# A change to a kernel

A Trainium2 kernel in Tile. Each change is traced through the code before it is run; then its result is given, and at the end why.

## The inputs

From the reference program:

~~~python
D_MODEL = 1024
BATCH = 1
SEQ = 1024
DEPTH = 1
N_META = 16
BLOCK = 128
PAD = BLOCK - N_META
WINDOW = 128
A_HEADS = 8
A_KV_HEADS = 2
A_HEAD_DIM = 64
B_HEADS = 8
B_HEAD_DIM = 64
B_Q_RANK = 256
B_KV_RANK = 128
IDX_HEADS = 4
IDX_DIM = 64
TOPK_MAX = 256
N_BUCKETS = 32
MAX_DISTANCE = 128
TOTAL_HEADS = A_HEADS + B_HEADS
D_FF = -(-8 * D_MODEL // (3 * 256)) * 256
EPS = 1e-6
NEG = -1e30
IN_WIDTHS = (A_HEADS * A_HEAD_DIM, A_KV_HEADS * A_HEAD_DIM, A_KV_HEADS * A_HEAD_DIM,
             B_Q_RANK, B_KV_RANK, IDX_HEADS * IDX_DIM, IDX_DIM, IDX_HEADS, 2 * D_MODEL)
IN_SPLITS = tuple(sum(IN_WIDTHS[:i + 1]) for i in range(len(IN_WIDTHS) - 1))
D_IN = sum(IN_WIDTHS)
kernel_name = "hybrid_gated_swa_sink_dsa_mla_block"
_drawn_inputs = setup_inputs
def setup_inputs(seed: int = 0) -> dict:
    key = jax.random.key(seed)
    ks = jax.random.split(key, 24)
    f32 = jnp.float32
    def dense(k, shape, fan_in):
        return jax.random.normal(k, shape, f32) * (fan_in ** -0.5)
    def gain(k, shape):
        return 1.0 + 0.05 * jax.random.normal(k, shape, f32)
    return {
        "x": jax.random.normal(ks[0], (BATCH, SEQ, D_MODEL), f32),
        "meta_tokens": jax.random.normal(ks[1], (N_META, D_MODEL), f32),
        "attn_norm_g": gain(ks[2], (DEPTH, D_MODEL)),
        "w_in": dense(ks[3], (DEPTH, D_MODEL, D_IN), D_MODEL),
        "b_gates": 0.02 * jax.random.normal(ks[4], (DEPTH, 2 * D_MODEL), f32),
        "q_norm_g": gain(ks[5], (DEPTH, B_Q_RANK)),
        "kv_norm_g": gain(ks[6], (DEPTH, B_KV_RANK)),
        "w_uq": dense(ks[7], (DEPTH, B_Q_RANK, B_HEADS * B_HEAD_DIM), B_Q_RANK),
        "w_uk": dense(ks[8], (DEPTH, B_KV_RANK, B_HEADS, B_HEAD_DIM), B_KV_RANK),
        "w_uv": dense(ks[9], (DEPTH, B_KV_RANK, B_HEADS, B_HEAD_DIM), B_KV_RANK),
        "idx_k_ln_g": gain(ks[10], (DEPTH, IDX_DIM)),
        "idx_k_ln_b": 0.02 * jax.random.normal(ks[11], (DEPTH, IDX_DIM), f32),
        "sinks": 0.5 * jax.random.normal(ks[12], (DEPTH, A_HEADS), f32),
        "rel_bias": 0.2 * jax.random.normal(ks[13], (N_BUCKETS, TOTAL_HEADS), f32),
        "w_branch_a": dense(ks[14], (DEPTH, A_HEADS * A_HEAD_DIM, D_MODEL), A_HEADS * A_HEAD_DIM),
        "w_branch_b": dense(ks[15], (DEPTH, B_HEADS * B_HEAD_DIM, D_MODEL), B_HEADS * B_HEAD_DIM),
        "w_out": dense(ks[16], (DEPTH, D_MODEL, D_MODEL), D_MODEL),
        "ffn_norm_g": gain(ks[17], (DEPTH, D_MODEL)),
        "w_ffn_gate": dense(ks[18], (DEPTH, D_MODEL, D_FF), D_MODEL),
        "w_ffn_up": dense(ks[19], (DEPTH, D_MODEL, D_FF), D_MODEL),
        "w_ffn_down": dense(ks[20], (DEPTH, D_FF, D_MODEL), D_FF),
        "final_norm_g": gain(ks[21], (D_MODEL,)),
    }
def setup_inputs(seed=0):
    import zlib
    import numpy as np
    out = dict(_drawn_inputs(seed))
    spreads = {}
    factors = {'attn_norm_g': 3.31,
     'b_gates': 8.0,
     'q_norm_g': 8.0,
     'kv_norm_g': 7.14,
     'idx_k_ln_g': 5.895,
     'idx_k_ln_b': 8.0,
     'sinks': 64.0,
     'rel_bias': 2.898,
     'ffn_norm_g': 6.502}
    for name, (base, spread) in spreads.items():
        noise = np.random.default_rng([zlib.crc32(name.encode()), seed]).standard_normal(out[name].shape)
        drawn = base * np.exp(spread * noise) if base else spread * noise
        out[name] = jnp.asarray(drawn.astype(out[name].dtype))
    for name, factor in factors.items():
        out[name] = (out[name] * factor).astype(out[name].dtype)
    return out
~~~

## The kernel

This version passes the check below. Parts that the changes do not touch are left out, as marked.

~~~python
from contextlib import ExitStack, nullcontext
import numpy as np
import concourse.bass as bass
from concourse import mybir
from concourse.masks import make_identity
F32 = mybir.dt.float32
F32R = mybir.dt.float32r
BF = mybir.dt.bfloat16
I32 = mybir.dt.int32
U16 = mybir.dt.uint16
AF = mybir.ActivationFunctionType
ALU = mybir.AluOpType
AX = mybir.AxisListType
PSUM = bass.MemoryType.PSUM
DRAM = bass.MemoryType.DRAM
P = 128
D = 1024
KC = D // P
T = 1024
NB = T // P
NM = 16
C = NM + T
FF = 2816
NF = FF // P
# ... lines 25 to 33 left out
WINOGRAD = {"m1": ("11", "11", None, ((0, 0, ALU.add),)), "m2": ("12", "21", None, ((0, 0, ALU.add),)),
# ... lines 35 to 39 left out
NTH = 5
# ... lines 41 to 53 left out
ONP = (("p", 2), ("dp", 1), ("dp", 1), ("dp", 1), ("p", 2), ("p", 2), ("p", 2), ("p", 2))
WA = dict(tag="wa", unit=512, bufs=4)
ORDER = [(0, 1, 2, 3)] + [(3, 2, 1, 0)] * 2 + [(0, 1, 3, 2)]
# ... lines 57 to 73 left out
def block_kernel(tc, nc, I, out):
    es = ExitStack()
    with es:
        dr = es.enter_context(tc.tile_pool(name="dr", bufs=1, space=DRAM))
        const = es.enter_context(tc.tile_pool(name="const", bufs=1))
        Program(tc, nc, I, out, dr, const).run()
class Program:
    def __init__(self, tc, nc, I, out, dr, const):
        self.tc, self.nc, self.I, self.out, self.dr, self.const = tc, nc, I, out, dr, const
        self.ps_es = ExitStack()
        self.tensor_insts = []
        self.turn = False
    def psum(self, mm, sp, tp, pv, gp=0):
        self.ps_es.close()
        for name, n in (("mm", mm), ("sp", sp), ("tp", tp), ("pv", pv), ("gp", gp)):
            if n:
                pool = self.ps_es.enter_context(self.tc.tile_pool(name=name, bufs=n, space=PSUM, reuse_waits="tile"))
                setattr(self, name, pool)
    def pool(self, name, bufs=1, side=None):
        return self.tc.tile_pool(name=name, bufs=bufs, side=side, reuse_waits="tile")
    def split(self, ps, hi, lo, scale=None, lo_pool=False):
        nc = self.nc
        if scale is None:
            nc.scalar.copy(hi, ps)
        else:
            nc.scalar.activation(hi, ps, AF.Copy, scale=scale)
        if lo_pool:
            nc.gpsimd.tensor_sub(lo, ps, hi.bitcast(F32))
        elif scale is None:
            nc.vector.tensor_sub(lo, ps, hi.bitcast(F32))
        else:
            nc.vector.scalar_tensor_tensor(lo, ps, scale, hi.bitcast(F32), op0=ALU.mult, op1=ALU.subtract)
# ... lines 106 to 129 left out
    def weights(self, pool, src, tag="w", unit=UNIT, raw_bufs=2, bufs=None, lo_dve=False, size=None, raw_pool=None):
# ... lines 131 to 133 left out
        p, kc = srcs[0].shape[:2]
# ... lines 135 to 137 left out
        for k0 in range(0, kc, per):
            kn = min(per, kc - k0)
            t = []
            for nm, dt, bf in zip(tags, (F32R, F32R, F32), (bufs, bufs, raw_bufs)):
                tl = (raw_pool if raw_pool and dt == F32 else pool).tile([p, size or unit], dt, name=nm, tag=nm, bufs=bf)
# ... lines 143 to 151 left out
    def matmul(self, *args, **kw):
        mm = self.nc.tensor.matmul(*args, **kw)
        self.tensor_insts.append(mm.ins)
        return mm
    def transpose(self, *args):
        mm = self.nc.tensor.transpose(*args)
        self.tensor_insts.append(mm.ins)
        return mm
    def mm3(self, ps, terms, after=None, start=True, stop=True, **kw):
        n = len(terms)
        for i, (lh, ll, rh, rl) in enumerate(terms):
            for k, (a, b) in enumerate(((lh, rh), (lh, rl), (ll, rh))):
                first = next(after) if after else None
                with self.tc.issue_after(first) if first else nullcontext():
                    mm = self.matmul(ps, a, b, start=start and i + k == 0, stop=stop and i == n - 1 and k == 2, **kw)
        return mm.ins
# ... lines 168 to 174 left out
        for _ in range(3):
# ... lines 176 to 184 left out
    def setup(self, tmp):
        nc, I, const = self.nc, self.I, self.const
# ... lines 187 to 195 left out
        raw = tmp.tile([rows, P], F32, name="vraw")
# ... lines 197 to 207 left out
        pt = self.tp.tile([P, 512], F32, name="tp", tag="tp")
# ... lines 209 to 219 left out
        pt = self.tp.tile([P, 512], F32, name="tp", tag="tp")
        nc.tensor.transpose(pt[:, :2], self.ln, self.ident[:2, :2])
        nc.vector.tensor_copy(self.lnT, pt[:, :2])
    def bias_tables(self, tmp):
        nc, I = self.nc, self.I
# ... lines 225 to 236 left out
    def load_bias(self, dst, k, h=0):
        src = self.bias_dram[k][:, :, :]
        skew = bass.AP(tensor=src.tensor, offset=src.offset + 127 + NT * h, ap=[[8 * NT - 1, P], [NT, dst.shape[1]], [1, 256]])
        self.nc.sync.dma_start(dst, skew)
    def phase1(self):
        nc, I = self.nc, self.I
# ... lines 243 to 249 left out
        self.ob_dram, self.ya_dram, self.gate_dram = [
            [[self.dr.tile([P, 512], F32, name=f"{nm}_dram{h}{c}") for c in range(n)] for h in range(2)]
# ... lines 252 to 262 left out
        self.xh = [[self.xhp.tile([P, 512], F32R, name=nm, tag=nm, bufs=8) for nm in ("oh", "ol")] for _ in range(KC)]
# ... lines 264 to 302 left out
    def load_x(self, xp):
        nc, I = self.nc, self.I
# ... lines 305 to 313 left out
    def load_index_weights(self):
        nc, src = self.nc, self.win(1152, 324)
# ... lines 316 to 323 left out
    def norm_x(self, xp):
        nc, I = self.nc, self.I
# ... lines 326 to 332 left out
        for half in range(2):
            blocks = list(range(4 * half, 4 * half + 4)) + ([NB] if half == 0 else [])
            ss = st[half]
# ... lines 336 to 358 left out
                pt = self.tp.tile([P, 512], F32, name="tp", tag="tp")
# ... lines 360 to 367 left out
    def x_parts(self, k, c):
        first = NM + 512
# ... lines 370 to 377 left out
    def indexer(self, ip):
        nc, I = self.nc, self.I
# ... lines 380 to 388 left out
            ps = self.mm.tile([P, 512], F32, name="ps", tag="ps")
# ... lines 390 to 399 left out
            pt = self.tp.tile([P, 512], F32, name="tp", tag="tp")
# ... lines 401 to 404 left out
        NBP = NB + 1
# ... lines 406 to 421 left out
            pt = self.tp.tile([P, 512], F32, name="tp", tag="tp")
# ... lines 423 to 430 left out
        ring = ((self.sp, "s"), (self.tp, "tp"), (self.mm, "ps"), (self.sp, "s"), (self.tp, "tp"), (self.mm, "ps"),
                (self.pv, "pv"))
        for j in range(1, NB):
            W = width(j)
            iqt = iqts[j]
            for h in range(4):
                r = wk.tile([P, C], F32, name="relu", tag="relu", bufs=2)
                for at, n in pieces(W):
                    pp, tg = ring[self.alt % len(ring)]
# ... lines 440 to 461 left out
    def proj_tokens(self, lp):
        nc = self.nc
        NBP = NB + 1
# ... lines 465 to 467 left out
        ss = lp.tile([P, 2 * NBP], F32, name="ssq")
        nc.vector.memset(ss, 1.0)
        for part in range(2):
# ... lines 471 to 473 left out
            for b in list(range(NB)) + ([NB] if part else []):
# ... lines 475 to 477 left out
                src = ps[:n, 256 - n0:256]
# ... lines 479 to 486 left out
    def latents(self, lp):
        nc, raw = self.nc, self.lraw
# ... lines 489 to 491 left out
        for bs in ([NB], [0, 1, 2, 3], [4, 5, 6, 7]):
# ... lines 493 to 498 left out
            for c in range(c0, 3):
                pt = self.tp.tile([P, 512], F32, name="tp", tag="tp")
# ... lines 501 to 503 left out
                dst = self.ck if c == 2 else [t[:, c] for t in self.qn]
# ... lines 505 to 509 left out
    def stored(self, lp, ps, dst, scale=None):
# ... lines 511 to 517 left out
    def sparse_inputs(self, lp):
        I, ck, qn = self.I, self.ck, self.qn
# ... lines 520 to 541 left out
    def feature_cols(self, ps, w, wcols, lo, n, after=None):
# ... lines 543 to 562 left out
    def window_setup(self, ap):
        nc = self.nc
        NBP = NB + 1
# ... lines 566 to 571 left out
        raw = ap.tile([P, NBP * P], F32, name="kraw", tag="kraw", bufs=1).rearrange("p (b h d) -> p b h d", b=NBP, h=2)
        for n, bs in ((P, slice(0, NB)), (NM, slice(NB, NBP))):
            nc.sync.dma_start(raw[:n, bs].rearrange("p b h d -> p b (h d)"), self.wv_dram[:n, bs])
            nc.scalar.copy(va[:n, bs, :, 0, :], raw[:n, bs])
# ... lines 576 to 582 left out
    def stacked(self, pool, dst, src):
        nc = self.nc
        raw = pool.tile([P, (NB + 1) * P], F32, name="kraw", tag="kraw", bufs=1)[:, :C]
        self.doubled(raw, src)
        nc.scalar.copy(dst, raw)
        nc.vector.tensor_sub(dst[64:], raw[64:], dst[64:].bitcast(F32))
    def window_queries(self, g, u):
        nc, ap = self.nc, self.ap
        raw = ap.tile([P, 4, 256], F32, name="qraw", tag="qraw", bufs=1)
        for m in range(2):
            src = self.wq_dram[2 * g + m][u // 2][:, 256 * (u % 2):256 * (u % 2) + 256]
            self.doubled(raw[:, 2 * m:2 * m + 2], src.rearrange("(e d) q -> d e q", e=2))
        hi, lo = ap.tile([P, 4, 256], F32R, name="qhi", tag="qhi", bufs=2), self.qlo_a[u % 2]
        nc.scalar.copy(hi, raw)
        nc.gpsimd.tensor_sub(lo[:64], raw[:64], hi[:64].bitcast(F32))
        return hi, lo
    def window_block(self, g, b, accp):
# ... lines 600 to 603 left out
        qc = slice(P * (b % 2), P * (b % 2) + P)
# ... lines 605 to 607 left out
        nm = ap.tile([P, 4], F32, name="nma", tag="nma", bufs=3)
        for hp in range(2):
            ps = self.sp.tile([P, 512], F32, name="s", tag="s")
            for e in range(2):
                h = 2 * hp + e
# ... lines 613 to 615 left out
                nc.vector.tensor_tensor_reduce(out=pr[:, h, :W], in0=s, in1=self.bt_a[:, 4 * g + h, 256 - W:], scale=-1.0,
                                               scalar=self.nsink[:, 4 * g + h:4 * g + h + 1], op0=ALU.add, op1=ALU.min,
                                               accum_out=nm[:, h:h + 1])
        es = ap.tile([P, 4], F32, name="esa", tag="esa", bufs=3)
        su = ap.tile([P, 4], F32, name="sua", tag="sua", bufs=3)
        nc.vector.tensor_add(es, self.sink[:, 4 * g:4 * g + 4], nm)
        nc.scalar.activation(es, es, AF.Exp)
        for h in range(4):
            nc.scalar.activation(pr[:, h, :W], pr[:, h, :W], AF.Exp, bias=nm[:, h:h + 1], scale=-1.0, accum_out=su[:, h:h + 1])
# ... lines 625 to 630 left out
        for i, (blk, at, n) in enumerate(tiles):
            pt = self.tp.tile([P, 512], F32, name="tp", tag="tp")
# ... lines 633 to 638 left out
            self.split(pt[:n], t[0][:n], t[1][:n])
# ... lines 640 to 645 left out
    def merge_heads(self, acc, o):
        nc = self.nc
        a = acc.rearrange("p (c e) q -> p c e q", e=2)
        for e in range(2):
            d = o[64 * e:64 * e + 64]
            nc.scalar.copy(d, a[64:, :, e, :])
            nc.vector.tensor_add(d, a[:64, :, e, :], d)
    def select_topk(self, ap):
# ... lines 654 to 662 left out
        def count(op, at, src, out=cnt):
            for j in rows:
                nc.vector.tensor_scalar(self.mask[j], src[j], at[:, j - 1:j], None, op0=op, op1=ALU.add, accum_out=out[:, j - 1:j])
# ... lines 666 to 674 left out
        for j in rows:
            half = self.mask[j].bitcast(U16)
            src = self.scores[j].bitcast(U16).rearrange("p (n e) -> p n e", e=2)[:, :, 0]
            nc.gpsimd.tensor_scalar(half, src, sign[:, j - 1:j], base[:, j - 1:j], op0=ALU.mult, op1=ALU.add)
# ... lines 679 to 702 left out
    def gates(self, *cuts):
# ... lines 704 to 707 left out
        marks = iter(marks)
        for c in range(16):
            w = self.gate_weights(c) if c else self.gate_w
            for half in range(2 if c < 16 - LATE else 1):
                self.gate(c, half, w, marks, 2 * c + half >= MMG)
    def gate(self, c, half, w, marks, both=False):
        nc = self.nc
        b0 = self.col["b_gates"]
        self.turn = not self.turn
        pool, tag = (self.mm, "ps") if both and self.turn else (self.gp, "gps")
        ps = pool.tile([P, 512], F32, name=tag, tag=tag)
        self.feature_cols(ps, w, slice(0, P), NM + 512 * half, 512, marks)
        t = self.wg.tile([P, 512], F32, name="gt", tag="gt", bufs=2)
        nc.scalar.activation(t, ps, AF.Tanh, scale=0.5, bias=self.vec[:, b0 + c:b0 + c + 1])
        nc.gpsimd.tensor_scalar(t, t, 0.5, 0.5, op0=ALU.mult, op1=ALU.add)
        nc.sync.dma_start(self.gate_dram[half][c], t)
    def phase_b(self):
        nc, I = self.nc, self.I
        self.psum(0, *BP, 1, 1)
        self.marks = []
        with self.pool("kv", side="right") as kvp, self.pool("slb", side="right") as wp:
# ... lines 729 to 731 left out
            first = self.queries(wp, 0, ORDER[0][0], qlo[0])
# ... lines 733 to 740 left out
            for pr in range(4):
                kb, vb = kv
                bt = wp.tile([P, 2, 256], F32, name="bt_b", tag="bt_b", bufs=2)
                self.load_bias(bt, 1, 2 * pr)
                for i, sb in enumerate(ORDER[pr]):
                    q = self.queries(wp, pr, sb, qlo[i % 2]) if pr + i else first
                    self.sparse_block(wp, pr, sb, q, kb, vb, pm, bt)
# ... lines 748 to 752 left out
            self.branch_b(0, self.wg, iter([self.marks[min(len(self.marks) - 1, int(len(self.marks) * a))] for a in at]))
        self.mask_es.close()
    def keys_values(self, kvp, pr):
# ... lines 756 to 760 left out
        raw = kvp.tile([P, NB, 2, 64], F32, name="vraw", tag="vraw", bufs=1)
        wc = slice(P * pr, P * pr + P)
        nc.sync.dma_start(raw.rearrange("p b h d -> p b (h d)"), self.bv_dram[:, :NB, wc])
        nc.scalar.copy(vb[:, :, :, 0, :], raw)
        nc.vector.tensor_sub(vb[:, :, :, 1, :], raw, vb[:, :, :, 0, :].bitcast(F32))
        raw = kvp.tile([64, 64], F32, name="mraw", tag="mraw", bufs=1)
        for e in range(2):
            r = slice(32 * e, 32 * e + NM)
            nc.sync.dma_start(raw[r], self.bv_dram[:NM, NB, P * pr + 64 * e:P * pr + 64 * e + 64])
            v = self.vm[pr % 2][r, e]
            nc.scalar.copy(v[:, :64], raw[r])
            nc.gpsimd.tensor_sub(v[:, 64:], raw[r], v[:, :64].bitcast(F32))
        return kb, vb
    def queries(self, wp, pr, sb, lo):
        nc = self.nc
        raw = wp.tile([P, 2, 256], F32, name="qraw", tag="qraw", bufs=2)
        src = self.bq_dram[pr][sb // 2][:, 256 * (sb % 2):256 * (sb % 2) + 256]
        self.doubled(raw, src.rearrange("(e d) q -> d e q", e=2))
        hi = wp.tile([P, 2, 256], F32R, name="qhi", tag="qhi", bufs=2)
        nc.scalar.copy(hi, raw)
        nc.vector.tensor_sub(lo[:64], raw[:64], hi[:64].bitcast(F32))
        return hi, lo
    def sparse_block(self, wp, pr, sb, q, kb, vb, pm, bt):
# ... lines 784 to 788 left out
        for e in range(2):
            for par in range(2):
                p = prs[par, e] = wp.tile([P, C], F32, name="pb", tag="pb", bufs=NPB)
                self.softmax_row(wp, 2 * sb + par, q, e, P * par, kb, bt, p,
                                 pmq[:, par, 32 * e:32 * e + NM], rs[:, par, e:e + 1])
        self.weighted_values(wp, pr, sb, prs, pmq, rs, vb, pm)
    def softmax_row(self, wp, j, q, h, qc, kb, bt, p, pmq, rs):
# ... lines 796 to 800 left out
        nc.gpsimd.tensor_add(near[:, 256 - nw:], bt[:, h, 256 - nw:], self.mask[j][:, W - nw:])
        init = -LOW
        for at, n in pieces(W):
            ps = self.sp.tile([P, 512], F32, name="s", tag="s")
# ... lines 805 to 807 left out
            for lo, hi, add in ((0, far, self.mask[j][:, at:at + far]), (max(far, 0), n, near[:, 256 - nw:])):
                if hi > lo:
                    nc.vector.tensor_tensor_reduce(out=p[:, at + lo:at + hi], in0=ps[:, lo:hi], in1=add, scale=-1.0, scalar=init,
                                                   op0=ALU.add, op1=ALU.min, accum_out=st[:, 0:1])
                    init = st[:, 0:1]
        nc.scalar.activation(p[:, :W], p[:, :W], AF.Exp, bias=st[:, 0:1], scale=-1.0, accum_out=rs)
        nc.gpsimd.tensor_scalar(pmq, p[:, :NM], 1.0, 1.0, op0=ALU.mult, op1=ALU.mult)
    def weighted_values(self, bp2, pr, sb, prs, pmq, rs, vb, pm):
# ... lines 816 to 821 left out
        nc.gpsimd.tensor_scalar(rb, rs.unsqueeze(3).to_broadcast([P, 2, 2, 64]), 1.0, 1.0, op0=ALU.mult, op1=ALU.mult)
        pt = self.tp.tile([P, 512], F32, name="tp", tag="tp")
# ... lines 824 to 826 left out
        self.split(pt[:64, :256], pmt[0][:64], pmt[1][:64])
        rt = bp2.tile([P, 256], F32, name="rt", tag="rt", bufs=2)
        nc.scalar.copy(rt, pt[:, 256:])
        for e in range(2):
            for r in range(0, 2 * sb + 2, 2):
                last = r == 2 * sb
                pt = self.tp.tile([P, 512], F32, name="tp", tag="tp")
                slots = [(r, 0), (r, 1), (r + 1, 1)] if last else [(r, 0), (r, 1), (r + 1, 0), (r + 1, 1)]
                for i, (rr, par) in enumerate(slots):
                    mm = nc.tensor.transpose(pt[:, P * i:P * i + P], prs[par, e][:, NM + P * rr:NM + P * rr + P], self.ident)
                    self.marks += [mm.ins] if i == len(slots) - 1 else []
                n = P * len(slots)
                t = [bp2.tile([P, 512], F32R, name=nm, tag=nm, bufs=3) for nm in ("pth", "ptl")]
                self.split(pt[:, :n], t[0][:, :n], t[1][:, :n])
                for i in range(2):
                    v = vb[:, r + i, e].rearrange("p o d -> p (o d)")
                    for k in range(2):
                        if last and i:
                            mm = nc.tensor.matmul(acc[:, e, P:], v, t[k][:, 256:384], start=False, stop=False)
                        else:
                            mm = nc.tensor.matmul(acc[:, e, :], v, t[k][:, 256 * i:256 * i + 256], start=r + i + k == 0, stop=False)
                        self.marks.append(mm.ins)
# ... lines 849 to 854 left out
    def load_o(self, pool, src, raw_bufs, bufs=8, lo_pool=True, ring=None):
        out = []
        for c in range(4):
            nm = "wa_raw" if ring else "oraw"
            raw = pool.tile([P, 512], F32, name=nm, tag=nm, bufs=raw_bufs)
            self.nc.sync.dma_start(raw, src[c])
            hi, lo = [(ring or pool).tile([P, 512], F32R, name=nm, tag=nm, bufs=bufs) for nm in ("oh", "ol")]
            self.split(raw, hi, lo, lo_pool=lo_pool)
            out.append((hi, lo))
        return out
    def out_weights(self, pool, nh, lo_dve=False):
        return self.weights(pool, self.I["w_out"][0][:, 512 * nh:512 * nh + 512].rearrange("(k p) n -> p k n", p=P), lo_dve=lo_dve)
    def branch_a(self):
        nc, I = self.nc, self.I
        n = LATE * KC * 3
        marks = iter([self.marks[int(len(self.marks) * LEND * (i - LFREE) / (n - LFREE))] if i >= LFREE else None for i in range(n)])
        for c in range(16 - LATE, 16):
            self.gate(c, 1, self.gate_weights(c), marks)
        pool = self.wg
        o = [self.load_o(pool, [self.oa_dram[half][:, c] for c in range(4)], 2, lo_pool=False, ring=self.xhp) for half in range(2)]
        n = KC * 2 * 4 * 3
        b0 = BSP[0]
        marks = iter([self.marks[int(len(self.marks) * (b0 + (BSP[1] - b0) * i / n))] for i in range(n)])
        for m in range(KC):
            w = self.weights(pool, I["w_branch_a"][0][:, P * m:P * m + P].rearrange("(k p) n -> p k n", p=P), raw_pool=pool, unit=512, bufs=WB)
            for half in range(2):
                hc = slice(512 * half, 512 * half + 512)
                ps = self.gp.tile([P, 512], F32, name="gps", tag="gps")
                self.mm3(ps, [(*w[k], *o[half][k]) for k in range(4)],
# ... lines 884 to 887 left out
                nc.scalar.copy(t, ps)
                nc.gpsimd.tensor_mul(t, t, g)
                nc.sync.dma_start(self.ya_dram[half][m], t)
    def branch_b(self, half, gp, marks=None):
        nc, I, pool = self.nc, self.I, self.wg
        o = self.load_o(pool, self.ob_dram[half], 2, lo_pool=False, ring=gp if half else self.xhp, bufs=4 if half else 8)
        banks = ((self.gp, "gps"), (self.tp, "tp"), (self.sp, "s"), (self.tp, "tp"), (self.sp, "s"))
        for at, m in enumerate(HALF1 if half else range(KC)):
            if half == 0 or m < KC - WB:
                self.wb[m] = self.weights(pool, I["w_branch_b"][0][:, P * m:P * m + P].rearrange("(k p) n -> p k n", p=P), raw_pool=pool, unit=512, bufs=WB)
            w = self.wb[m]
            y, g = [gp.tile([P, 512], F32, name=nm, tag=nm, bufs=GB if half else 2) for nm in ("gt", "ga")]
            nc.sync.dma_start(g, self.gate_dram[half][8 + m])
            self.mixed_in = nc.sync.dma_start(y, self.ya_dram[half][m]).ins
            bank, tag = banks[m % len(banks) if half else 0]
            ps = bank.tile([P, 512], F32, name=tag, tag=tag)
            self.mm3(ps, [(*w[k], *o[k]) for k in range(4)], marks)
            if half:
                nc.vector.tensor_mul(g, g, ps)
                nc.vector.tensor_add(self.X[f"2{m // 4 + 1}"][:, m % 4], y, g)
                self.load_out_weights(at)
            else:
                nm = ("oh", "ol")[m % 2]
                self.mixed.append(self.xhp.tile([P, 512], F32, name=nm, tag=nm, bufs=8))
                nc.vector.tensor_mul(g, g, ps)
                nc.gpsimd.tensor_add(self.mixed[m], y, g)
    def load_out_weights(self, at):
        for name in WOUT_AT.get(at, ()):
            i, j = int(name[0]) - 1, int(name[1]) - 1
            src = self.I["w_out"][0][512 * i:512 * i + 512, 512 * j:512 * j + 512].rearrange("(k p) n -> p k n", p=P)
            with self.tc.issue_after(self.mixed_in):
# ... lines 919 to 928 stand in the diff
            nc.scalar.copy(X[f"1{m // 4 + 1}"][:, m % 4], self.mixed[m])
        with self.pool("merge", side="right") as gp:
# ... lines 931 to 951 stand in the diff
                    self.norm_transposed(self.pending.pop(0))
        self.pending = []
        banks = lambda name: [(self.sp if name in ("m2", "m5") else self.mm).tile(
            [P, 512], F32, name="s" if name in ("m2", "m5") else "ps", tag="s" if name in ("m2", "m5") else "ps") for _ in range(4)]
        self.winograd(X, W, 4, ("m1", "m5", "m6", "m3", "m2", "m7", "m4"), banks, nc.vector, nc.gpsimd, done)
        while self.pending:
            self.norm_transposed(self.pending.pop(0))
        mes.close()
    def winograd(self, a, b, kc, order, banks, seng, teng, done=None):
        nc = self.nc
        a, b, sums = dict(a), dict(b), {}
        def combine(eng, d, name, dst, x, y, op):
            for k in range(kc):
                eng.tensor_tensor(d[dst][:, k], d[x][:, k], d[y][:, k], op=op)
            d[name] = d[dst]
        sub, plus = ALU.subtract, ALU.add
        for at, name in enumerate(order):
            if name == "m5":
                combine(seng, a, "s1", "21", "21", "22", plus)
                combine(teng, b, "t1", "12", "12", "11", sub)
            elif name == "m6":
                combine(seng, a, "s2", "s1", "s1", "11", sub)
                combine(teng, b, "t2", "t1", "22", "t1", sub)
            elif name == "m3":
                combine(seng, a, "s3", "11", "22", "s2", sub)
                combine(teng, b, "t3", "11", "t2", "11", sub)
                combine(seng, a, "s4", "s2", "12", "s2", sub)
                combine(teng, b, "t4", "t2", "t2", "21", sub)
            an, bn, old, to = WINOGRAD[name]
            ps4 = sums[name] = sums[old] if old else banks(name)
            ops = []
            rows = name == "m4" and done
            for k in range(kc):
                ops.append((self.parts(a[an][:, k], self.fwp, ("fhl",), 4, False), self.parts(b[bn][:, k], self.rp, ("th", "tl"), NTH, True)))
            for k, i in [(k, i) for i in range(4) for k in range(kc)] if rows else [(k, i) for k in range(kc) for i in range(4)]:
                c = slice(P * i, P * i + P)
                x, y = ops[k]
                self.mm3(ps4[i], [(x[0][:, c], x[1][:, c], *y)], start=not old and k == 0, stop=k == kc - 1, skip_group_check=bool(old))
                if k < kc - 1:
                    continue
                for half, nh, op in to:
                    h = self.h1[:, 4 * half + i, 512 * nh:512 * nh + 512]
# ... lines 994 to 999 stand in the diff
        self.nc.scalar.activation(junk, self.h1[:, b, 512 * nh:512 * nh + 512], AF.Square, accum_out=ss)
    def row_scale(self, b):
        nc = self.nc
        t = self.hp.tile([P, 3], F32, name="rh", tag="rh", bufs=4)
        v, y, z = [t[:, k:k + 1] for k in range(3)]
        nc.vector.tensor_scalar(v, self.ss[:, b, :1], self.ss[:, b, 1:], D * EPS, op0=ALU.add, op1=ALU.add)
        yi = y.bitcast(I32)
        nc.vector.tensor_scalar(yi, v.bitcast(I32), 1, None, op0=ALU.logical_shift_right)
        nc.vector.tensor_scalar(yi, yi, -1.0, float(0x5F3759DF), op0=ALU.mult, op1=ALU.add)
        for s in (1, 2, 16):
            nc.vector.scalar_tensor_tensor(z, y, y, v, op0=ALU.mult, op1=ALU.mult)
            self.scaled_dve = nc.vector.scalar_tensor_tensor(y, z, -3.0 * s * s, y, op0=ALU.add, op1=ALU.mult).ins
        return y
    def norm_scaled(self, b):
        nc = self.nc
        r = self.row_scale(b)
        x = self.xs[b] = self.hp.tile([P, D], F32, name="xs", tag="xs", bufs=2)
        self.scaled_act = nc.scalar.activation(x, self.h1[:, b, :], AF.Copy, scale=r).ins
    def norm_transposed(self, b):
        nc, x = self.nc, self.xs[b]
        gcol = self.col["ffn_norm_g"]
        for kh in range(2):
            pt = self.sp.tile([P, 512], F32, name="s", tag="s")
            for k in range(4):
                nc.tensor.transpose(pt[:, P * k:P * k + P], x[:, 512 * kh + P * k:512 * kh + P * k + P], self.ident)
            g = self.vec[:, gcol + 4 * kh:gcol + 4 * kh + 4]
            dst = self.B[f"{kh + 1}{b // 4 + 1}"]
            nc.vector.tensor_mul(dst[:, :, P * (b % 4):P * (b % 4) + P], pt.rearrange("p (k t) -> p k t", k=4),
                                 g.unsqueeze(2).to_broadcast([P, 4, P]))
    def phase_ffn(self):
        nc, I = self.nc, self.I
# ... lines 1031 to 1038 stand in the diff
            e.tensor_sub(cut["t1"], cut["12"], cut["11"])
# ... lines 1040 to 1056 stand in the diff
            hi, lo = t[:, 0], t[:, 1]
        else:
# ... lines 1059 to 1113 stand in the diff
            for a, nm in zip(raws, ("w_ffn_gate", "w_ffn_up")):
                r = wp.tile([P, 4, 256], F32, name="fr", tag="fr", bufs=4)
                with self.tc.issue_after(self.mixed_in) if q == 0 else nullcontext():
                    nc.sync.dma_start(r, I[nm][0][512 * kh:512 * kh + 512, 256 * q:256 * q + 256].rearrange("(k p) n -> p k n", p=P))
                for i in range(2):
                    a[f"{i + 1}{kh + 1}"] = r[:, :, P * i:P * i + P]
        def weight(a, name):
            if name == "s2":
                t = wp.tile([P, 2, 4, P], F32, name="fs", tag="fs", bufs=2)
                a["s1"], a["s2"] = t[:, 0], t[:, 1]
                nc.vector.tensor_add(a["s1"], a["21"], a["22"])
                nc.vector.tensor_sub(a["s2"], a["s1"], a["11"])
            elif name == "s3":
                a["s3"] = a["s1"]
                nc.vector.tensor_sub(a["s3"], a["11"], a["21"])
            elif name == "s4":
                a["s4"] = a["s2"]
                nc.vector.tensor_sub(a["s4"], a["12"], a["s2"])
            t = wp.tile([P, 2, 4, P], F32R, name="fhl", tag="fhl", bufs=4)
            hi, lo = t[:, 0], t[:, 1]
# ... lines 1134 to 1182 stand in the diff
def bucket_onehot():
    d = np.maximum(255 - np.arange(NT), 0)
    half = NBUCK // 2
    large = half + (np.log(np.maximum(d, 1).astype(np.float32) / half) / np.float32(np.log(128 / half)) * (NBUCK - half)).astype(np.int32)
    b = np.where(d < half, d, np.minimum(large, NBUCK - 1))
    hot = np.zeros((NBUCK, 2, NT), np.float32)
    hot[b, :, np.arange(NT)] = 1.0
    hot[NBUCK - 1, 1, :] -= 1.0
    return hot
def kernel(**inputs):
    import concourse.bacc as bacc
    import concourse.tile as tile
    from concourse.bass_utils import run_bass_kernel_spmd
    nc = bacc.Bacc("TRN2", target_bir_lowering=False, num_devices=1)
    arrays = {name: np.ascontiguousarray(inputs[name]) for name in _INS}
    arrays["c_hot"] = bucket_onehot()
    I = {k: nc.dram_tensor(f"in_{k}", a.shape, mybir.dt.from_np(a.dtype), kind="ExternalInput").ap() for k, a in arrays.items()}
    out = nc.dram_tensor("out_y", (1, T, D), F32, kind="ExternalOutput").ap()
    with tile.TileContext(nc, schedule_with_timeline_sim=True) as tc:
        block_kernel(tc, nc, I, out)
    r = run_bass_kernel_spmd(nc, [{f"in_{k}": a for k, a in arrays.items()}], core_ids=[0])
    return r.results[0]["out_y"]
~~~

## The check

Each version is built for the chip and then run in the instruction-level simulator with its race detector on. The run must end, and the outputs must be finite and agree with the reference within bounds. A version can fail by a data race, a semaphore race, a deadlock, NaN or inf, wrong values, a read of memory that it has not written, or a refusal by the build. The simulator fills memory that was never written with NaN and refuses most reads of bytes that still belong to an earlier tile. Tile gives a tile its slot at its first write; tiles of one tag take their slots in the order in which the code first writes them, while other ready work may be reordered; a deadlock over slots is found when the kernel is built.

## Change 1, to the kernel above

~~~diff
--- before.py
+++ after.py
@@ -919,10 +919,12 @@
                 self.nc.sync.dma_start(self.W[name], src)
     def phase_mix(self):
         nc, I = self.nc, self.I
-        self.h_es = ExitStack()
+        self.act_dram = {nm: [self.dr.tile([P, 512], F32, name=f"act{nm}_{k}") for k in range(NF // 2)]
+                         for nm in ("11", "12", "22", "s1", "s2", "s3", "s4")}
+        self.h1_dram = [self.dr.tile([P, D], F32, name=f"h1_dram{b}") for b in range(NB)]
+        self.f_es, mes = ExitStack(), ExitStack()
         self.B, self.xs = {}, {}
-        mes = ExitStack()
-        self.fwp = self.h_es.enter_context(self.pool("fwp"))
+        self.fwp = self.f_es.enter_context(self.pool("fwp"))
         xp = mes.enter_context(self.pool("mixed"))
         X, W = self.X, self.W = [{ij: xp.tile([P, 4, 512], F32, name=f"{nm}{ij}") for ij in ("11", "12", "21", "22")} for nm in "xw"]
         for m in range(KC):
@@ -931,21 +933,20 @@
             self.branch_b(1, gp)
         self.xh_es.close()
         self.psum(4, 4, 0, 0)
-        hp = self.hp = self.h_es.enter_context(self.pool("h1", side="right"))
-        self.h1 = hp.tile([P, NB, D], F32, name="h1")
-        self.ss = hp.tile([P, NB, 2], F32, name="ss")
+        bp = self.f_es.enter_context(self.pool("fb", side="right"))
+        for ij in ("11", "21", "12", "22"):
+            self.B[ij] = bp.tile([P, 4, 512], F32, name=f"hb{ij}", tag=f"b{ij}", bufs=1)
+        self.bp = bp
+        hp = mes.enter_context(self.pool("h1", side="right"))
+        self.open_h1(hp)
         for b in range(NB):
             with self.tc.issue_after(self.mixed_in):
                 nc.sync.dma_start(self.h1[:, b, :], I["x"][0][P * b:P * b + P, :])
-        for ij in ("11", "21"):
-            self.B[ij] = hp.tile([P, 4, 512], F32, name=f"hb{ij}")
-        self.rp = self.h_es.enter_context(self.pool("ring", side="right"))
-        self.B["22"] = self.rp.tile([P, 4, 512], F32, name="b22")
-        self.b12_es = ExitStack()
-        self.B["12"] = self.b12_es.enter_context(self.pool("b12", side="right")).tile([P, 4, 512], F32, name="b12")
+        self.rp = mes.enter_context(self.pool("ring", side="right"))
         def done(b, nh):
             self.squares(b, nh)
             if nh == 0:
+                nc.sync.dma_start(self.h1_dram[b], self.h1[:, b, :])
                 self.norm_scaled(b)
                 self.pending.append(b)
                 if len(self.pending) > 1:
@@ -994,6 +995,10 @@
                     nc.vector.tensor_tensor(h, h, ps4[i], op=op)
                     if done and (name, half, nh) in (("m3", 0, 1), ("m2", 0, 0), ("m7", 1, 1), ("m4", 1, 0)):
                         done(4 * half + i, nh)
+    def open_h1(self, hp):
+        self.hp = hp
+        self.h1 = hp.tile([P, NB, D], F32, name="h1")
+        self.ss = hp.tile([P, NB, 2], F32, name="ss")
     def squares(self, b, nh):
         ss = self.ss[:, b, nh:nh + 1]
         junk = self.hp.tile([P, 512], F32, name="sq", tag="sq", bufs=1)
@@ -1031,8 +1036,12 @@
         es = ExitStack()
         tp = es.enter_context(self.pool("tok"))
         B = self.B
-        for nm in ("t1", "t2", "t3", "t4"):
+        for nm in ("t1", "t2", "t4"):
             B[nm] = tp.tile([P, 4, 512], F32, name=f"b{nm}", tag=f"b{nm}", bufs=1)
+        self.Bhi = {nm: tp.tile([P, 4, 512], F32R, name=f"h{nm}", tag=f"h{nm}", bufs=1) for nm in ("11", "21", "t2", "t1", "t3", "22", "t4")}
+        self.Blo = {}
+        self.places = iter(((tp, "spare"), (self.bp, "b11"), (self.bp, "b21"), (tp, "bt2"), (tp, "bt1"), (self.bp, "b12"), (self.bp, "b22")))
+        B["t3"] = B["12"]
         for at, n in CUTS:
             cut = {nm: B[nm][:, :, at:at + n] for nm in B}
             e = nc.gpsimd if at < 128 else nc.vector
@@ -1040,17 +1049,25 @@
             e.tensor_sub(cut["t2"], cut["22"], cut["t1"])
             nc.gpsimd.tensor_sub(cut["t3"], cut["22"], cut["12"])
             nc.gpsimd.tensor_sub(cut["t4"], cut["21"], cut["t2"])
-        self.b12_es.close()
         ap = es.enter_context(self.pool("act"))
-        for q in range(0, NF // 2 - 1, 2):
-            a = {ij: ap.tile([P, 2, 512], F32, name=f"a{ij}", tag=f"a{ij}", bufs=1) for ij in ("11", "12", "21", "22")}
-            self.ffn_hidden(ap, q, B, {ij: t[:, 0] for ij, t in a.items()})
-            self.ffn_hidden(ap, q + 1, B, {ij: t[:, 1] for ij, t in a.items()})
-            self.ffn_down(ap, q, a)
-        self.ffn_last(tp, ap, NF // 2 - 1, B)
+        for q in range(NF // 2):
+            self.ffn_hidden(ap, q)
         es.close()
-        self.h_es.close()
+        self.f_es.close()
+        with self.pool("down") as dp, self.pool("h2", side="right") as hp:
+            self.open_h1(hp)
+            self.ffn_down(dp)
         self.ps_es.close()
+    def operand(self, name):
+        nc, hi = self.nc, self.Bhi[name]
+        if name not in self.Blo:
+            raw = self.B[name]
+            pool, tag = next(self.places)
+            lo = self.Blo[name] = pool.tile([P, 4, 512], F32R, name=f"l{name}", tag=tag, bufs=1)
+            for k in range(4):
+                nc.scalar.copy(hi[:, k], raw[:, k])
+                (nc.gpsimd if k == 3 else nc.vector).tensor_sub(lo[:, k], raw[:, k], hi[:, k].bitcast(F32))
+        return hi, self.Blo[name]
     def parts(self, src, ring, tags, bufs, lo_pool):
         if len(tags) == 1:
             t = ring.tile([P, 2, 512], F32R, name=tags[0], tag=tags[0], bufs=bufs)
@@ -1059,55 +1076,7 @@
             hi, lo = [ring.tile([P, 512], F32R, name=t, tag=t, bufs=bufs) for t in tags]
         self.split(src, hi, lo, lo_pool=lo_pool)
         return hi, lo
-    def ffn_down(self, ap, q, a):
-        nc = self.nc
-        w = [ap.tile([P, 2, D], F32, name=f"wd{i}", tag=f"wd{i}", bufs=1) for i in range(2)]
-        for i in range(2):
-            for k in range(2):
-                r = P * (2 * (q + k) + i)
-                nc.sync.dma_start(w[i][:, k], self.I["w_ffn_down"][0][r:r + P, :])
-        b = {f"{i + 1}{j + 1}": w[i][:, :, 512 * j:512 * j + 512] for i in range(2) for j in range(2)}
-        def banks(name):
-            pool, tag = (self.sp, "s") if name in ("m5", "m2") else (self.mm, "ps")
-            return [pool.tile([P, 512], F32, name=tag, tag=tag) for _ in range(4)]
-        self.winograd(a, b, 2, ("m1", "m5", "m6", "m3", "m7", "m4", "m2"), banks, nc.vector, nc.gpsimd)
-    def ffn_last(self, tp, ap, q, B):
-        nc = self.nc
-        act = [[ap.tile([P, 2, 512], F32R, name=f"act{h}{k}", tag=f"a{h + 1}{k + 1}", bufs=1) for k in range(2)] for h in range(2)]
-        self.ffn_hidden(ap, q, B, None, act)
-        wt = [ap.tile([P, 2, D], F32R, name=f"wl{k}", tag=f"wd{k}", bufs=1) for k in range(2)]
-        wd = []
-        for i in range(2):
-            raw = self.fwp.tile([P, D], F32, name="fr", tag="fr", bufs=4)
-            nc.sync.dma_start(raw, self.I["w_ffn_down"][0][P * (2 * q + i):P * (2 * q + i) + P, :])
-            hi, lo = [t[:, i] for t in wt]
-            nc.scalar.copy(hi, raw)
-            nc.gpsimd.tensor_sub(lo, raw, hi.bitcast(F32))
-            wd.append((hi, lo))
-        fin = [tp.tile([P, 2, D], F32, name=f"fin{k}", tag=f"bt{k + 1}", bufs=1) for k in range(3)]
-        nc.sync.dma_start(fin[0][:, 0, :], self.I["final_norm_g"].unsqueeze(0).to_broadcast([P, D]))
-        nc.gpsimd.tensor_scalar(fin[0][:, 0, :], fin[0][:, 0, :], -1.0 / 256, 1.0, op0=ALU.mult, op1=ALU.mult)
-        for b in (4, 5, 6, 7, 0, 1, 2, 3):
-            half, bc = b // 4, slice(P * (b % 4), P * (b % 4) + P)
-            for nh in range(2):
-                nc_ = slice(512 * nh, 512 * nh + 512)
-                ps = self.sp.tile([P, 512], F32, name="s", tag="s")
-                self.mm3(ps, [(act[half][0][:, i, bc], act[half][1][:, i, bc], wd[i][0][:, nc_], wd[i][1][:, nc_])
-                              for i in range(2)])
-                h = self.h1[:, b, nc_]
-                nc.vector.tensor_add(h, ps, h)
-                self.squares(b, nh)
-            r = self.row_scale(b)
-            y = fin[1 + b // 2 % 2][:, b % 2, :]
-            for nh in range(0, 2, ONP[b][1]):
-                c = slice(512 * nh, 512 * nh + 512 * ONP[b][1])
-                if ONP[b][0][nh] == "p":
-                    nc.scalar.activation(y[:, c], self.h1[:, b, c], AF.Copy, scale=r)
-                    nc.gpsimd.tensor_mul(y[:, c], y[:, c], fin[0][:, 0, c])
-                else:
-                    nc.vector.scalar_tensor_tensor(y[:, c], self.h1[:, b, c], r, fin[0][:, 0, c], op0=ALU.mult, op1=ALU.mult)
-                nc.sync.dma_start(self.out[0, P * b:P * b + P, c], y[:, c])
-    def ffn_hidden(self, ap, q, B, raw, act=None):
+    def ffn_hidden(self, ap, q):
         nc, I, wp = self.nc, self.I, self.fwp
         raws = [{}, {}]
         for kh in range(2):
@@ -1134,49 +1103,135 @@
             nc.scalar.copy(hi, a[name])
             nc.gpsimd.tensor_sub(lo, a[name], hi.bitcast(F32))
             return hi, lo
-        def product(wname, bname):
+        def product(wname, bname, banks=None):
             w = [weight(a, wname) for a in raws]
-            self.turn = not self.turn
-            pool, tag = (self.sp, "s") if self.turn else (self.mm, "ps")
-            banks = [pool.tile([P, 512], F32, name=tag, tag=tag) for _ in range(2)]
+            first = banks is None
+            if first:
+                self.turn = not self.turn
+                pool, tag = (self.sp, "s") if self.turn else (self.mm, "ps")
+                banks = [pool.tile([P, 512], F32, name=tag, tag=tag) for _ in range(2)]
+            hi, lo = self.operand(bname)
             for k in range(4):
-                hi = self.rp.tile([P, 512], F32R, name="th", tag="th", bufs=NTH)
-                lo = self.rp.tile([P, 512], F32R, name="tl", tag="tl", bufs=NTH)
-                late = q == 0 and bname == "21"
-                with self.tc.issue_after(self.scaled_act) if late else nullcontext():
-                    nc.scalar.copy(hi, B[bname][:, k])
-                with self.tc.issue_after(self.scaled_dve) if late and k < 3 else nullcontext():
-                    (nc.gpsimd if k == 3 else nc.vector).tensor_sub(lo, B[bname][:, k], hi.bitcast(F32))
                 for ps, (wh, wl) in zip(banks, w):
-                    self.mm3(ps, [(wh[:, k], wl[:, k], hi, lo)], start=k == 0, stop=k == 3)
+                    self.mm3(ps, [(wh[:, k], wl[:, k], hi[:, k], lo[:, k])], start=first and k == 0, stop=k == 3,
+                             skip_group_check=not first)
             return banks
-        def temp():
-            return [ap.tile([P, 512], F32, name="ft", tag="ft", bufs=8) for _ in range(2)]
-        def added(x, banks, out=None):
-            out = out or temp()
+        def copies(banks):
+            out = [ap.tile([P, 512], F32, name="ft", tag="ft", bufs=8) for _ in range(2)]
             for k in range(2):
-                nc.vector.tensor_add(out[k], banks[k], x[k])
+                nc.scalar.copy(out[k], banks[k])
             return out
-        def swiglu(pair, half, i):
-            gate, up = pair
-            nc.scalar.activation(gate, gate, AF.Silu)
-            dst = raw[f"{half + 1}{i + 1}"] if raw else gate
-            nc.vector.tensor_mul(dst, gate, up)
-            if act:
-                self.split(gate, act[half][0][:, i], act[half][1][:, i])
-        self.turn = True
-        p = product("11", "11")
-        p1 = temp()
-        for k in range(2):
-            nc.scalar.copy(p1[k], p[k])
-        swiglu(added(p1, product("12", "21")), 0, 0)
-        u2 = added(p1, product("s2", "t2"))
-        p5 = product("s1", "t1")
-        u4 = added(u2, p5)
-        u3 = added(u2, product("s3", "t3"), u2)
-        swiglu(added(u3, p5), 1, 1)
-        swiglu(added(u4, product("s4", "22"), u4), 1, 0)
-        swiglu(added(u3, product("22", "t4"), u3), 0, 1)
+        def added(x, banks):
+            for k in range(2):
+                nc.vector.tensor_add(x[k], banks[k], x[k])
+            return x
+        act = {}
+        def swiglu(pair, name, gate=None):
+            g = gate or pair[0]
+            nc.scalar.activation(g, pair[0], AF.Silu)
+            act[name] = ap.tile([P, 512], F32, name=f"a{name}", tag=f"a{name}", bufs=1)
+            nc.vector.tensor_mul(act[name], pair[1], g)
+            if name != "21":
+                nc.sync.dma_start(self.act_dram[name][q], act[name])
+        x = product("11", "11")
+        p1 = copies(x)
+        swiglu(added(p1, product("12", "21")), "11")
+        product("s2", "t2", x)
+        u2 = copies(x)
+        y = product("s1", "t1")
+        p5 = copies(y)
+        product("s3", "t3", x)
+        swiglu(added(p5, x), "22")
+        product("s4", "22", y)
+        swiglu(added(u2, y), "21")
+        s1, s2, s4 = [ap.tile([P, 512], F32, name=nm, tag=nm, bufs=1) for nm in ("s1", "s2", "s4")]
+        nc.vector.tensor_add(s1, act["21"], act["22"])
+        nc.vector.tensor_sub(s2, s1, act["11"])
+        nc.vector.tensor_sub(act["21"], act["11"], act["21"])
+        product("22", "t4", x)
+        swiglu(x, "12", ap.tile([P, 512], F32, name="ft", tag="ft", bufs=8))
+        nc.vector.tensor_sub(s4, act["12"], s2)
+        for nm, t in (("s1", s1), ("s2", s2), ("s3", act["21"]), ("s4", s4)):
+            nc.sync.dma_start(self.act_dram[nm][q], t)
+    def ffn_down(self, dp):
+        nc, I, kc = self.nc, self.I, NF // 2
+        b = {}
+        src = {}
+        def load(ij):
+            i, j = int(ij[0]) - 1, int(ij[1]) - 1
+            b[ij] = [dp.tile([P, 512], F32, name=f"wd{ij}_{k}", tag=f"wd{ij}_{k}", bufs=1) for k in range(kc)]
+            src[ij] = [I["w_ffn_down"][0][P * (2 * k + i):P * (2 * k + i) + P, 512 * j:512 * j + 512] for k in range(kc)]
+        def split(src, hi, lo, pool):
+            nc.scalar.copy(hi, src)
+            (nc.gpsimd if pool else nc.vector).tensor_sub(lo, src, hi.bitcast(F32))
+        fin = [dp.tile([P, 2, D], F32, name=f"fin{k}", tag=f"fin{k}", bufs=1) for k in range(2)]
+        gain = dp.tile([P, D], F32, name="gain")
+        sums = {}
+        for name in ("m1", "m5", "m6", "m3", "m7", "m2", "m4"):
+            an, bn, old, to = WINOGRAD[name]
+            fresh = {"m1": "11", "m5": "12", "m6": "22", "m2": "21"}.get(name)
+            if fresh:
+                load(fresh)
+            last = name == "m4"
+            ops = []
+            pool, tag = (self.sp, "s") if name in ("m5", "m2") else (self.mm, "ps")
+            ps4 = sums[name] = sums[old] if old else [pool.tile([P, 512], F32, name=tag, tag=tag) for _ in range(4)]
+            for k in range(kc):
+                x = dp.tile([P, 512], F32, name="da", tag="da", bufs=6)
+                nc.sync.dma_start(x, self.act_dram[an][k])
+                if fresh:
+                    nc.sync.dma_start(b[fresh][k], src[fresh][k])
+                e = nc.gpsimd if k % 2 else nc.vector
+                if name == "m5":
+                    e.tensor_sub(b["12"][k], b["12"][k], b["11"][k])
+                elif name == "m6":
+                    e.tensor_sub(b["12"][k], b["22"][k], b["12"][k])
+                elif name == "m7":
+                    e.tensor_sub(b["11"][k], b["12"][k], b["11"][k])
+                elif name == "m4":
+                    e.tensor_sub(b["12"][k], b["12"][k], b["21"][k])
+                y = b[{"t1": "12", "t2": "12", "t3": "11", "t4": "12"}.get(bn, bn)][k]
+                if last:
+                    xh, xl, yh, yl = [dp.tile([P, 512], F32R, name=f"{nm}_{k}", tag=tg, bufs=1)
+                                      for nm, tg in (("xh", f"wd11_{k}"), ("xl", f"wd22_{k}"), ("yh", f"wd21_{k}"),
+                                                     ("yl", f"wd12_{k - 1}" if k else "spare"))]
+                else:
+                    xh, xl, yh, yl = [dp.tile([P, 512], F32R, name=nm, tag=nm, bufs=4) for nm in ("xh", "xl", "yh", "yl")]
+                split(x, xh, xl, False)
+                split(y, yh, yl, True)
+                ops.append((xh, xl, yh, yl))
+            if name == "m1":
+                for t in range(NB):
+                    nc.sync.dma_start(self.h1[:, t, :], self.h1_dram[t])
+            if name == "m7":
+                nc.sync.dma_start(gain, I["final_norm_g"].unsqueeze(0).to_broadcast([P, D]))
+                nc.gpsimd.tensor_scalar(gain, gain, -1.0 / 256, 1.0, op0=ALU.mult, op1=ALU.mult)
+            for k, i in [(k, i) for i in range(4) for k in range(kc)] if last else [(k, i) for k in range(kc) for i in range(4)]:
+                c = slice(P * i, P * i + P)
+                xh, xl, yh, yl = ops[k]
+                self.mm3(ps4[i], [(xh[:, c], xl[:, c], yh, yl)], start=not old and k == 0, stop=k == kc - 1, skip_group_check=bool(old))
+                if k < kc - 1:
+                    continue
+                for half, nh, op in to:
+                    t = 4 * half + i
+                    h = self.h1[:, t, 512 * nh:512 * nh + 512]
+                    nc.vector.tensor_tensor(h, h, ps4[i], op=op)
+                    if (name, half, nh) in (("m3", 0, 1), ("m2", 0, 0), ("m7", 1, 1), ("m4", 1, 0)):
+                        self.squares(t, nh)
+                        if nh == 0:
+                            self.final(t, fin[t // 2 % 2][:, t % 2, :], gain)
+    def final(self, b, y, gain):
+        nc = self.nc
+        r = self.row_scale(b)
+        mode, n = ONP[(b + 4) % 8]
+        for nh in range(0, 2, n):
+            c = slice(512 * nh, 512 * nh + 512 * n)
+            if mode[nh] == "p":
+                nc.scalar.activation(y[:, c], self.h1[:, b, c], AF.Copy, scale=r)
+                nc.gpsimd.tensor_mul(y[:, c], y[:, c], gain[:, c])
+            else:
+                nc.vector.scalar_tensor_tensor(y[:, c], self.h1[:, b, c], r, gain[:, c], op0=ALU.mult, op1=ALU.mult)
+            nc.sync.dma_start(self.out[0, P * b:P * b + P, c], y[:, c])
 _INS = ["x", "meta_tokens", "attn_norm_g", "w_in", "b_gates", "q_norm_g", "kv_norm_g", "w_uq", "w_uk", "w_uv",
         "idx_k_ln_g", "idx_k_ln_b", "sinks", "rel_bias", "w_branch_a", "w_branch_b", "w_out", "ffn_norm_g",
         "w_ffn_gate", "w_ffn_up", "w_ffn_down", "final_norm_g"]
~~~

### Trace

1. Hunks in order.
- `phase_mix` head: DRAM tiles `act_dram` (7 names, 11 each) and `h1_dram` (8), with stacks `f_es` and `mes`.
- `phase_mix` body: pool `fb` holds the four B tiles (tags b11, b21, b12, b22). `h1` and `ring` move into `mes`. `done` stores h1 rows.
- `open_h1` is split out.
- `phase_ffn`: tiles t1, t2, t4, seven `Bhi`, the iterator `places`, t3 over B["12"], a loop of 11 `ffn_hidden`, then pools `down` and `h2`.
- `operand` caches hi/lo. The old `ffn_down` and `ffn_last` go.
- `ffn_hidden`: banks accumulate across products, activations go to DRAM.
- New `ffn_down` and `final`.

2. Pool nesting. Left side: `fwp`, `mixed`. Right side: `fb`, `h1`, `ring`. `mes.close()` drops ring, h1, mixed, leaving fwp above const on the left and fb at the base of the right. Then `tok` and `act` open on the left and close before `f_es`. The order is last in, first out on both sides.

3. Does h1 survive the closed pool? `done(b, 0)` fires at ("m2",0,0) and ("m4",1,0). `norm_scaled(b)` reads the whole row at the same place, so both column halves are final there: half 0 had nh=1 finished at m3, half 1 at m7. The DMA to `h1_dram[b]` follows the last add, and `ffn_down` reads it back into the new `self.h1` under m1, before the first traced add. Tile tracks both the DRAM tile and the SBUF tile. Closed.

4. Space. In the mix phase the pools are the old ones regrouped: fwp 40 KiB, mixed 64, B 32, h1 with xs and sq 42, ring 20, so 198 plus small tiles and const, unchanged in sum. FFN: tok is 24 + 56 + 8 = 88, fb 32, fwp 40, act 16 + 8 + 6 = 30, so 190. Down: weights 4·11·2 = 88, da 12, fin 16, gain 4, four split rings 32, spare 2, so 154; h2 adds about 34, giving 188. Both stay under the 198 that already fits beside const.

5. In-place t3. `cut["t1"]` reads 12 and 11, t2 reads 22 and t1, and then `tensor_sub(cut["t3"], cut["22"], cut["12"])` overwrites 12 with 22 − 12. No later line reads the old 12, and t4 reads 21 and t2. Across VectorE and GpSimd the same-tile dependency is tracked.

6. Does a `lo` tile displace a live raw tile? The first calls of `operand` run 11, 21, t2, t1, t3, 22, t4, and `places` gives spare, b11, b21, bt2, bt1, b12, b22. lo21 takes raw 11, whose last reader is operand 11. lo_t2 takes raw 21, last read by t4 and operand 21. lo_t1 takes raw t2. lo_t3 takes raw t1. lo22 takes B["12"], which is t3, just split. lo_t4 takes raw 22, just split. Each predecessor's readers stand earlier in the code. For q from 1 on, `name not in self.Blo` is false and no raw tile is touched. All seven hi and lo tiles have separate slots.

7. PSUM accumulation in `ffn_hidden`. x gets 11·11 with start at k=0. `copies(x)` saves p1, and s2·t2 adds with start=False, giving u2. s3·t3 adds to give u3, and 22·t4 with t4 = 21 − t2 finishes "12". y is p5, then p5 + s4·22. `added(p5, x)` is u3 + p5 ("22"), and `added(u2, y)` is "21". These equal the old formulas. Per the Trainium skill's PSUM page, the bits stay set until a `first_mm` in that bank, and a synchronised read of a partial sum is allowed. Each bank holds one 512-column tile, so no other start clears it.

8. Could the banks run out? Three pairs per q alternate between sp and mm: q=0 puts x and y in one pool, z in the other; q=1 swaps. Each pool has four banks, two pairs. The q=1 z pair waits for an old x or y, whose last reader (`swiglu(x, "12", …)` or `added(u2, y)`) needs nothing from q=1. No cycle.

9. The silu gate for "12" goes to an SBUF `ft` tile, and VectorE multiplies PSUM x[1] by it: one PSUM input, legal. Activation tiles: s1 = 21+22, s2 = s1−11, act21 = 11−21 after s1 has read it, s4 = 12−s2. The names written to DRAM are 11, 22, 12, s1 to s4, exactly those the seven products read. "21" alone is not stored and not needed.

10. Weight combinations in `ffn_down`. m5: 12−11 = t1. m6: 22−t1 = t2. m3 uses 22. m7: t2−11 = t3 in b11. m2 loads 21. m4: t2−21 = t4, as in `winograd`. Rows `P * (2 * k + i)` match act k with parity i, for k=0, 5 and 10 alike.

11. Ring depth as a question: `xh` has 4 buffers while 11 splits are written before the matmul loop in the code. Does the write for k=4 wait forever? It needs the k=0 matmuls, which need only the k=0 operands and the banks. Those are ready work and may go ahead of the k=4 write, on which they do not depend. `da` at 6 is released by the splits. For m4 the loop is i outermost, so all 11 must live together, and there each has its own slot.

12. m4 slots. xh_k takes wd11_k, last read in m7. xl_k takes wd22_k, last read in m3. yh_k takes wd21_k, whose last reader is the subtraction at the same k. yl_k takes wd12_{k−1}, split one trip earlier; k=0 takes spare. At k=10, wd12_10 stays raw. No tile needs itself released.

13. Finishing order. Products m3, m7, m2, m4: half 0 gets squares nh=1 at m3 and nh=0 at m2, then `final`. Half 1 gets them at m7 and m4. `gain` is written under m7, before the first `final`. `fin` slots repeat at t=4 for t=0, ordered after its output DMA by same-tile tracking. m2 takes sp banks after m3's adds, and m4 comes after m7.

14. Removed `issue_after` edges only shaped order; data dependencies remain. The riskiest new access is the reuse of live-looking slots by `places` and in m4, closed by the order of operand calls and by the subtraction before each split. The remaining doubt is the four-deep ring under eleven splits. The forecast is a pass.

Verdict before the run: it passes the check (chance of passing: 84 in 100).

### Result

The version passed the check. It also gave the right result on a Trainium2 chip.

## Why change 1 passed

A near version read memory that it had not written, or went out of bounds:

~~~text
RuntimeError: Attempt to read data for sbuf tensor h1_12583 (id: 1773) accessed memory that's potentially conflicting with
  - xs_9380 (line 1021, 
~~~

From that version to this one:

~~~diff
--- before.py
+++ after.py
@@ -1144,11 +1144,11 @@
         swiglu(added(p5, x), "22")
         product("s4", "22", y)
-        swiglu(added(u2, y), "12")
-        product("22", "t4", x)
-        swiglu(x, "21", ap.tile([P, 512], F32, name="ft", tag="ft", bufs=8))
+        swiglu(added(u2, y), "21")
         s1, s2, s4 = [ap.tile([P, 512], F32, name=nm, tag=nm, bufs=1) for nm in ("s1", "s2", "s4")]
         nc.vector.tensor_add(s1, act["21"], act["22"])
         nc.vector.tensor_sub(s2, s1, act["11"])
         nc.vector.tensor_sub(act["21"], act["11"], act["21"])
+        product("22", "t4", x)
+        swiglu(x, "12", ap.tile([P, 512], F32, name="ft", tag="ft", bufs=8))
         nc.vector.tensor_sub(s4, act["12"], s2)
         for nm, t in (("s1", s1), ("s2", s2), ("s3", act["21"]), ("s4", s4)):
@@ -1201,5 +1201,5 @@
                 split(y, yh, yl, True)
                 ops.append((xh, xl, yh, yl))
-            if name == "m5":
+            if name == "m1":
                 for t in range(NB):
                     nc.sync.dma_start(self.h1[:, t, :], self.h1_dram[t])
~~~

The passing code could most easily have broken at the read-back of h1. `open_h1` makes a fresh tile in pool `h2`, and the first accesses traced to it besides the loads are in m1: the printed table gives m1 `((0, 0, ALU.add),)`. At k = 10, for i = 0 to 3, `nc.vector.tensor_tensor(h, h, ps4[i], op=op)` therefore reads columns 0 to 511 of rows t = 0 to 3. `if name == "m1":` places all eight `self.h1[:, t, :]` loads from `h1_dram` ahead of that loop in the code, so Tile orders the add after them.

The near version has `if name == "m5":` there. The m1 add then precedes every load in the code and reads bytes last owned by a tile of the mix phase. The message says exactly this: a read of `h1` conflicts with `xs`, the tile of `norm_scaled`. It does not print the reading instruction; the m1 add is the likely one. Rule, from the message and the code: for most instructions, the bytes of a new tile must be written before their first read, in code order.

The near version's swap of the names "12" and "21" is a separate fault. The removed code stored the s4 product under "12" and the t4 product under "21", so wrong values would likely follow; not run.

The trace in hindsight. The forecast was right. Step 3 decided it: the read-back comes "under m1, before the first traced add", which is exactly the line that the near version moved. Step 7, which gives "21" to u2 plus y and "12" to the bank with t4, also settles the naming. Space recounts to 198, 190 and 188 KiB. Step 9's "exactly those the seven products read", step 10's "m3 uses 22", step 12's last readers of wd22 and wd11, and step 13's bank order rest partly on left-out `WINOGRAD` lines. The result settles the four-deep rings under eleven splits and the slot reuse through `places`. Step 14 ranked those above the h1 load.

To carry over. When an accumulator is spilled to DRAM and reopened as a new tile, find the first product whose result is added into it and check that the reload stands before that add in the code.
